# A change to a kernel

A Trainium2 kernel in raw Bass. Each change is traced through the code before it is run; then its result is given, and at the end why.

## The inputs

From the reference program:

~~~python
D_MODEL = 1024
BATCH = 1
SEQ = 128
DEPTH = 1
DEC_BATCH = 1
DEC_SEQ = 512
PAST_LEN = 256
GRID_W = 64
HG_WIDTH = D_MODEL // 2
HG_DK = 128
HG_HEADS = HG_WIDTH // HG_DK
HG_DV = HG_WIDTH // HG_HEADS
HY_WIDTH = D_MODEL - HG_WIDTH
N_IN = 5 * HG_WIDTH + 3 * HY_WIDTH
CHUNK = 64
CONV_W = 3
D_FF = 2816
HY_BANDS = 16
HY_EMB = 1 + 2 * HY_BANDS
HY_ORDER = 64
HY_TARGET = 1e-2
HY_FAST = 0.3
HY_SLOW = 1.5
EPS = 1e-6
kernel_name = "hybrid_hgrn2_hyena_diffusion_step"
F32 = jnp.float32
_drawn_inputs = setup_inputs
def setup_inputs(seed: int = 0) -> dict:
    key = jax.random.key(seed)
    ks = jax.random.split(key, 32)
    n = lambda k, s, sc: jax.random.normal(k, s, F32) * sc
    D = D_MODEL
    return {
        "x_prompt": n(ks[0], (BATCH, SEQ, D), 1.0),
        "x_sample": n(ks[1], (DEC_BATCH, DEC_SEQ, D), 1.0),
        "state_hgrn": n(ks[2], (DEC_BATCH, DEPTH, 2, HG_HEADS, HG_DK, HG_DV), 0.5),
        "c": n(ks[3], (DEC_BATCH, D), 1.0),
        "c_ctx": n(ks[4], (D,), 1.0),
        "w_in": n(ks[5], (DEPTH, D, N_IN), D ** -0.5),
        "w_out": n(ks[6], (DEPTH, D, D), D ** -0.5),
        "ada_w": n(ks[7], (DEPTH, D, 6 * D), 0.5 * D ** -0.5),
        "ada_b": n(ks[8], (DEPTH, 6 * D), 0.02),
        "norm1_w": 1.0 + n(ks[9], (DEPTH, D), 0.05),
        "norm2_w": 1.0 + n(ks[10], (DEPTH, D), 0.05),
        "hg_lb_fwd": n(ks[11], (DEPTH, HG_WIDTH), 1.0),
        "hg_lb_bwd": n(ks[12], (DEPTH, HG_WIDTH), 1.0),
        "hg_norm_w": 1.0 + n(ks[13], (DEPTH, HG_WIDTH), 0.05),
        "hy_conv_w": n(ks[14], (DEPTH, CONV_W, 3 * HY_WIDTH), 0.6),
        "hy_w1": n(ks[15], (DEPTH, HY_EMB, HY_ORDER), HY_EMB ** -0.5),
        "hy_b1": n(ks[16], (DEPTH, HY_ORDER), 0.1),
        "hy_freq1": 1.0 + n(ks[17], (DEPTH, HY_ORDER), 0.05),
        "hy_w2": n(ks[18], (DEPTH, HY_ORDER, HY_ORDER), HY_ORDER ** -0.5),
        "hy_b2": n(ks[19], (DEPTH, HY_ORDER), 0.1),
        "hy_freq2": 1.0 + n(ks[20], (DEPTH, HY_ORDER), 0.05),
        "hy_w3": n(ks[21], (DEPTH, HY_ORDER, 2 * HY_WIDTH), HY_ORDER ** -0.5),
        "hy_d": n(ks[22], (DEPTH, HY_WIDTH), 1.0),
        "hy_norm_w": 1.0 + n(ks[23], (DEPTH, HY_WIDTH), 0.05),
        "ffn_w_up": n(ks[24], (DEPTH, D, 2 * D_FF), D ** -0.5),
        "ffn_conv_w": n(ks[25], (DEPTH, CONV_W, 2 * D_FF), 0.6),
        "ffn_w_down": n(ks[26], (DEPTH, D_FF, D), D_FF ** -0.5),
        "final_norm_w": 1.0 + n(ks[27], (D,), 0.05),
    }
def setup_inputs(seed=0):
    import zlib
    import numpy as np
    out = dict(_drawn_inputs(seed))
    spreads = {}
    factors = {'state_hgrn': 8.0,
     'norm2_w': 4.025,
     'hg_norm_w': 8.0,
     'hy_b1': 8.0,
     'hy_freq1': 8.0,
     'hy_b2': 7.586,
     'hy_freq2': 8.0,
     'hy_norm_w': 5.827}
    for name, (base, spread) in spreads.items():
        noise = np.random.default_rng([zlib.crc32(name.encode()), seed]).standard_normal(out[name].shape)
        drawn = base * np.exp(spread * noise) if base else spread * noise
        out[name] = __import__('jax').numpy.asarray(drawn.astype(out[name].dtype))
    for name, factor in factors.items():
        out[name] = (out[name] * factor).astype(out[name].dtype)
    return out
~~~

## The kernel

This version passes the check below. Parts that the changes do not touch are left out, as marked.

~~~python
import math
from contextlib import ExitStack
import numpy as np
import concourse.bass as bass
from concourse import mybir
F32 = mybir.dt.float32
F32R = mybir.dt.float32r
U32 = mybir.dt.uint32
U8 = mybir.dt.uint8
ALU = mybir.AluOpType
ACT = mybir.ActivationFunctionType
AX = mybir.AxisListType
P = 128
D = 1024
KD = D // P
TS, TP = 512, 128
T = TS + TP
# ... lines 18 to 25 left out
HEADS = 4
HW = 512
NC = HW // P
# ... lines 29 to 55 left out
for _g in range(HEADS):
# ... lines 57 to 179 left out
    c["masks"] = np.stack([((i >> (l + 1)) == (j >> (l + 1))) & ((i >> l) != (j >> l))
                           for l in range(LEVELS)], 1).astype(np.uint32)
    order = np.concatenate([np.arange(0, TS, 2), np.arange(1, TS, 2)])
    def feats(L, pos):
        t = np.linspace(0.0, 1.0, L, dtype=np.float32)[pos]
        bands = np.linspace(1e-4, 15, 16, dtype=np.float32)
        ang = (np.float32(2.0 * math.pi) * pos[:, None].astype(np.float32) * bands[None, :] / np.float32(L)).astype(np.float32)
        return t, np.concatenate([t[:, None], np.cos(ang), np.sin(ang)], 1)
    ts, fs = feats(TS, order)
    tp, fp = feats(TP, np.arange(TP))
    f = np.concatenate([fs, fp]).T.astype(np.float32).reshape(NEMB, NT, P)
    c["feats"] = np.ascontiguousarray(f[:, list(SIDES[0] + SIDES[1])].reshape(NEMB, 2 * SIDE))
    deltas = np.abs(np.linspace(math.log(1e-2) / 1.5, math.log(1e-2) / 0.3, HW, dtype=np.float32))
    dec = np.exp(-np.concatenate([ts, tp])[:, None] * deltas[None, :]).astype(np.float32)
    c["decay"] = np.ascontiguousarray(dec.reshape(NT, P, HW).transpose(1, 0, 2))
    th = math.pi * (2 * np.arange(TS // 2) + 1) / (2 * TS)
    n = order.reshape(2, 2, P)
    def tab(shift):
        a = n[..., None] * th if not shift else (n[..., None] + 0.5) * th
        return np.stack([np.cos(a), np.sin(a)], 0)
    c["ktab"] = np.ascontiguousarray(tab(0).transpose(3, 0, 1, 2, 4).astype(np.float32))
    c["utab"] = np.ascontiguousarray(tab(1).transpose(3, 0, 1, 2, 4).astype(np.float32))
    inv = tab(1).reshape(2, 2, 2 * P, 2, P) / TS
    c["itab"] = np.ascontiguousarray(inv.transpose(4, 3, 0, 1, 2).astype(np.float32))
    tg = math.pi * (2 * np.arange(TP) + 1) / (2 * TP)
    m = np.arange(TP)
    k = np.stack([np.cos(m[:, None] * tg), np.sin(m[:, None] * tg)], 1)
    u = np.stack([np.cos((m[:, None] + 0.5) * tg), np.sin((m[:, None] + 0.5) * tg)], 1)
    v = (u.transpose(2, 1, 0)) / TP
    c["ptab"] = np.ascontiguousarray(np.stack([k, u, v], 1).astype(np.float32))
    return c
def ap(t, offset, dims):
    base = t[:]
    return bass.AP(tensor=base.tensor, offset=offset, ap=[base.ap[0], *[list(d) for d in dims]])
def build(nc, io):
    ctx = ExitStack()
    def sb(stack, name, shape, dt=F32):
        return stack.enter_context(nc.sbuf_tensor(name, [P, *shape], dt))
    sems = {}
    def sem(name):
        if name not in sems:
            sems[name] = ctx.enter_context(nc.semaphore(name))
        return sems[name]
    with ctx:
        raw = sb(ctx, "raw", [RING, UNIT])
        lead = ExitStack()
        sb(lead, "below_hi", [2, UNIT])
        lead_hi = sb(lead, "lead_hi", [2, UNIT])
        sb(lead, "below_lo", [2, UNIT])
        lead_lo = sb(lead, "lead_lo", [2, UNIT])
        lead.close()
        w_hi = sb(ctx, "w_hi", [SPLITS, UNIT], F32R)
        w_lo = sb(ctx, "w_lo", [SPLITS, UNIT], F32R)
        h_hi = sb(ctx, "h_hi", [KD, T], F32R)
        h_lo = sb(ctx, "h_lo", [KD, T], F32R)
        vec = sb(ctx, "vec", [NVEC])
# ... lines 236 to 241 stand in the diff
        bound = sb(ctx, "bound", [5, 2 * NC])
        stat = sb(ctx, "stat", [3, 2, NT])
        rhy = sb(ctx, "rhy", [3, NT])
        knorm = sb(ctx, "knorm", [2, 2 * NC])
        mid = ExitStack()
        ends = ExitStack()
        grow2 = sb(ends, "grow2", [2, D])
        fnw = sb(ends, "fnw", [D])
        tmix = sb(ends, "tmix", [D])
        ends.close()
        kspec = sb(mid, "kspec", [2, 2, 2, HW])
        kspec_p = sb(mid, "kspec_p", [2, HW])
        early = ExitStack()
        xin = sb(early, "xin", [NT, D])
        hfull = sb(early, "hfull", [2, T])
        feats = sb(early, "feats", [2 * SIDE])
        w1 = sb(early, "w1", [NHID])
        w2 = sb(early, "w2", [NHID])
        hcol = sb(early, "hcol", [4])
        w3 = sb(early, "w3", [2 * HW])
        w3sd = sb(early, "w3sd", [2, HW])
        hid = sb(early, "hid", [2, SIDE])
        arg = sb(early, "arg", [2, SIDE])
        decay = sb(early, "decay", [NT, HW])
        filt = sb(early, "filt", [2, NT, HW])
        size = sb(early, "size", [2, HW])
        ktab = sb(early, "ktab", [2, 2, 2, 2 * P])
        ptab_k = sb(early, "ptab_k", [2, TP])
        row_e = sb(early, "row_e", [HW])
        part = sb(early, "part", [2, HW])
        early.close()
        heads_v = ExitStack()
        o_hg = sb(heads_v, "o_hg", [NC, T])
        vtok = sb(heads_v, "vtok", [NT, HW])
        heads_v.close()
        turned = ExitStack()
        sb(turned, "below_ut", [NC, T])
        ut = sb(turned, "ut", [NT, HW])
        turned.close()
        x1 = sb(mid, "x1", [2, NT, HW])
        wide = ExitStack()
        x2 = sb(wide, "x2", [NC, CONV])
        u_hy = sb(wide, "u_hy", [NC, T])
        hg = ExitStack()
        masks = sb(hg, "masks", [LEVELS, P], U8)
        KK = sb(hg, "KK", [2, T])
        kc = sb(hg, "kc", [2, T])
        qs = sb(hg, "qs", [T])
        TT = [sb(hg, "TT", [2 * T]), sb(hg, "TU", [T])]
        QQ = sb(hg, "QQ", [2, T])
        state0 = sb(hg, "state0", [2, HEADS, P])
        kdiag = kc[:, 1, :]
        scores = sb(hg, "scores", [T])
        ktok = sb(hg, "ktok", [2, 4, P])
        states = sb(hg, "states", [2, 3, P])
        newst = sb(hg, "newst", [2, P])
# ... lines 298 to 326 left out
        ps = ctx.enter_context(nc.psum_tensor("ps", [P, 8, 512], F32))
# ... lines 328 to 330 left out
        def banks(b, n=T, off=0):
            return ap(ps, b * 512 + off, [(1, n)])
        def linker(eng, own):
            count = {}
            def link(ins, name=None):
                name = name or own
                count[name] = count.get(name, 0) + 1
                ins.then_inc(sem(name), 1)
                eng.wait_ge(sem(name), count[name])
# ... lines 340 to 355 left out
        def step_at(n):
            return divmod(n - FIRST_STEP, STEPS) if 2 * HEAD_TILES <= n < FIRST_STEP + HEADS * STEPS else None
# ... lines 358 to 387 left out
        FIRST_TURN = FIRST_STEP + HEADS * STEPS
# ... lines 389 to 399 left out
        block = ctx.enter_context(nc.Block())
        @block.sync
        def _(eng):
# ... lines 403 to 411 left out
                for r in range(r0, r1):
                    if r >= RING:
                        kind, *which = STREAM[r - RING]
                        if kind == "ada":
                            eng.wait_ge(sem("ada_used"), 2 * which[0] + which[1] // 2 + 1)
                        else:
                            eng.wait_ge(sem("hi_ready"), which[0] + 1)
                            eng.wait_ge(sem("lo_ready"), which[0] + 1)
                    kind, *which = STREAM[r]
                    if kind == "ada" and which[0] < ADA_EARLY:
                        load_pair(raw[:, r % RING, :], *which, f"raw_in{r % RING}")
                        continue
                    s, half = ada_source(*which) if kind == "ada" else weight_source(*which)
                    load(raw[:, r % RING, :], io["slots"][s, :, half * UNIT:(half + 1) * UNIT], f"raw_in{r % RING}")
            load(feats[0:NEMB, :], io["feats"], "ld_filt")
            load(w1[0:NEMB, :], io["hy_w1"][0], "ld_filt")
            fetch(0, 4)
            for i in range(NT):
                load(xin[:, i, :], x_rows(i), f"ld_x{i}")
            fetch(4, 5)
            for q in range(PIECES):
                load_pair(apart(q), APART, q, f"ld_apart{q}")
            fetch(5, len(STREAM))
            stores = [(i, cols) for i in range(NT) for cols in y_parts(i)]
            for n, (i, cols) in enumerate(stores):
                eng.wait_ge(sem("y_ready"), n + 1)
                dst = io["y_sample"][0][i * P:(i + 1) * P, :] if i < TS // P else io["y_prompt"][0]
                load(dst.rearrange("t (n c) -> t n c", c=HW)[:, cols, :], x1[:, cols, i, :], "stored")
            eng.wait_ge(sem("stored"), 16 * len(stores))
            eng.wait_ge(sem("state_stored"), 16 * HEADS)
        @block.gpsimd
        def _(eng):
            def load(dst, src, name):
                eng.dma_start(dst, src).then_inc(sem(name), 16)
            def store_state(h):
                eng.wait_ge(sem("new_states"), h + 1)
                load(io["new_state"][0, 0].rearrange("d h k w -> h k d w")[h], newst[:, :, :], "state_stored")
            def gate_out(which):
                eng.wait_ge(sem("mod_ready"), ADA_ORDER.index(5 + 6 * which) + 1)
                col = (2 + 3 * which) * KD
                for s in range(2):
                    eng.dma_start(gates[which, s].rearrange("(k p) -> p k", p=P), mod[:, col:col + KD, s],
                                  allow_slow_non_contiguous=True).then_inc(sem("gate_out"), 16)
            load(vec[:, :], io["vec"], "ld_vec")
            for rows in (slice(0, NHID), slice(NHID, P)):
                load(w3[rows, :], io["hy_w3"][0], "ld_w3")
            load(decay[:, :, :], io["decay"], "ld_decay")
            load(ident[:, :], io["ident"], "ld_ident")
            load(ktab[:, :, :, :, :], io["ktab"], "ld_ktab")
            load(ptab_k[:, :, :], io["ptab"][:, 0], "ld_ktab")
            total = feats[:, 0:HW]
            for n in range(1, NT - 1):
                eng.wait_ge(sem("size_max"), n + 1)
                if n > 1:
                    eng.wait_ge(sem("size_added"), n - 1)
                nc.gpsimd.tensor_tensor(total, total, sizes(n)[:, 0, :], ALU.add).then_inc(sem("size_added"), 1)
            eng.wait_ge(sem("h_split"), KD)
# ... lines 469 to 481 stand in the diff
            eng.wait_ge(sem("hy_conv"), 3 * NC)
            eng.wait_ge(sem("gate_out"), 4 * 16)
            load(grow1[:, :, :], gates[0].partition_broadcast(P), "ld_gate1")
            eng.wait_ge(sem("udft"), 4)
            load(tab[:, :].rearrange("p (a b c d) -> p a b c d", a=2, b=2, c=2), io["itab"], "ld_tab")
            for n in range(2):
                cols = slice(n * HW, (n + 1) * HW)
                eng.wait_ge(sem("raw_gated"), n + 1)
                eng.dma_start(x1[:, n, 0:NT - 1, :], io["x_sample"][0].rearrange("(i p) c -> p i c", p=P)[:, :, cols],
                              accum_op=ALU.add).then_inc(sem("ld_res"), 16)
                eng.dma_start(x1[:, n, NT - 1, :], io["x_prompt"][0][:, cols], accum_op=ALU.add).then_inc(sem("ld_res"), 16)
            eng.wait_ge(sem("zspec_ready"), 3)
            load(grow2[:, :, :], gates[1].partition_broadcast(P), "ld_gate2")
            load(fnw[:, :], io["final_norm_w"].partition_broadcast(P), "ld_fnw")
        @block.scalar
        def _(eng):
            link = linker(eng, "act_own")
            A = nc.scalar.activation
            def split_hi(n):
                if n >= NU:
                    return
                src = arrived(eng, ("weight", n))
                if n >= SPLITS:
                    unit_free(eng, n - SPLITS)
                elif n >= 2:
                    eng.wait_ge(sem("ada_used"), 2 * APART + 2)
                A(w_hi[:, n % SPLITS, :], src, ACT.Copy).then_inc(sem("hi_ready"), 1)
            def spread(src, pad, half, name):
                if half == 0:
                    A(pad[:, 1:1 + 5 * PADROW].rearrange("p (r c) -> p r c", c=PADROW)[:, :, 0:GRID],
                      src.rearrange("p (r c) -> p r c", c=GRID), ACT.Copy).then_inc(sem(name), 1)
                else:
                    A(pad[:, 1 + 5 * PADROW:1 + PADS].rearrange("p (r c) -> p r c", c=PADROW)[:, :, 0:GRID],
                      src[:, 0:3 * GRID].rearrange("p (r c) -> p r c", c=GRID), ACT.Copy)
                    A(pad[:, 1 + PADS:1 + CONV], src[:, 3 * GRID:HT], ACT.Copy).then_inc(sem(name), 1)
            def ada_row(e):
                eng.wait_ge(sem("ada_used"), 2 * e + 2)
                if e:
                    eng.wait_ge(sem("ada_cols"), e)
                A(ada_buffer(e), ps[:, ADA_BANK[e], :], ACT.Copy).then_inc(sem("ada_row"), 1)
            def row_norm(which, i, x, junk):
                link(A(junk, x, ACT.Square, accum_out=stat[:, which, 0, i:i + 1]))
                A(stat[:, which, 1, i:i + 1], stat[:, which, 0, i:i + 1], ACT.Sqrt, scale=1.0 / D,
                  bias=eps[:, :]).then_inc(sem("norm_ready"), 1)
            def modulate(k):
                m = mod_col(k)
                eng.wait_ge(sem("gain_ready"), k // 2 + 1)
                eng.wait_ge(sem("h_turned"), k + 1)
                if k >= 2:
                    eng.wait_ge(sem("h_split"), k - 1)
                A(hfull[:, k % 2, 0:TS], ps[:, x_bank(k), :], ACT.Identity,
                  scale=gain[:, 0, k, 0:1], bias=mod[:, m, 0:1])
                A(hfull[:, k % 2, TS:T], x_prompt(k), ACT.Identity,
                  scale=gain[:, 0, k, 1:2], bias=mod[:, m, 1:2]).then_inc(sem("h_full"), 1)
            for rows in (slice(0, NHID), slice(NHID, P)):
                eng.dma_start(hcol[rows, :], io["vec"][0:NHID, VEC["b1"]:VEC["b1"] + 4]).then_inc(sem("ld_hcol"), 16)
                eng.dma_start(w2[rows, :], io["hy_w2"][0]).then_inc(sem("ld_hid"), 16)
            eng.wait_ge(sem("ones_ready"), 3)
            eng.wait_ge(sem("ld_vec"), 16)
            A(silu_c[:, :, 0], v("c", 0, KD), ACT.Silu)
            A(silu_c[:, :, 1], v("c_ctx", 0, KD), ACT.Silu).then_inc(sem("silu_c"), 1)
            A(stat[:, 2, 0, 0:1], eps[:, :], ACT.Sin)
            for i in range(2):
                eng.wait_ge(sem("arg_ready"), i + 1)
                A(hid[:, i, :], arg[:, 1, :], ACT.Sin, scale=-TURN).then_inc(sem("hid_ready"), 1)
# ... lines 547 to 550 left out
                row_norm(0, i, xin[:, i, :], ap(kspec_p, 0, [(1, D)]))
            def take_odd(n):
                cs = spectrum(n)[1]
                eng.wait_ge(sem("kdft"), n + 1)
                if n >= 2:
                    eng.wait_ge(sem("kspec_ready"), n - 1)
                A(part[:, cs, :], ps[:, 4 + 2 * cs + 1, :], ACT.Copy).then_inc(sem("kodd"), 1)
            def tap_abs(n):
                eng.wait_ge(sem("taps_ready"), n + 1)
                if n >= 2:
                    eng.wait_ge(*size_free(n))
                A(sizes(n), filt[:, :, TAP_ORDER[n], :], ACT.Abs).then_inc(sem("abs_ready"), 1)
            ada_row(0)
            norm1(0)
            norm1(1)
            norm1(2)
            take_odd(0)
            norm1(3)
            norm1(4)
            take_odd(1)
            split_hi(0)
            modulate(0)
            modulate(1)
            take_odd(2)
            tap_abs(0)
            tap_abs(1)
            ada_row(1)
            tap_abs(2)
            tap_abs(3)
            take_odd(3)
            tap_abs(4)
            split_hi(1)
            ada_row(2)
            eng.wait_ge(sem("tap_summed"), 1)
            A(ap(arg, 0, [(1, HW)])[0:2 * GROUP], ps[0:2 * GROUP, 1, :], ACT.Copy).then_inc(sem("sums_row"), 1)
            for k in range(2, 6):
                modulate(k)
            ada_row(3)
            modulate(6)
            modulate(7)
            split_hi(2)
            split_hi(3)
            eng.wait_ge(sem("kspec_ready"), 5)
            def step(h, j):
                if j < KTURN - 1:
                    eng.wait_ge(sem("k_next"), 8 * h + j + 1)
                    if j:
                        eng.wait_ge(sem("head_steps"), h * STEPS + j)
                    A(kc[:, j % 2, :], ap(KK, 0, [(2 << j, T >> (j + 1)), (T + (1 << j), 2), (1, 1 << j)]),
                      ACT.Copy).then_inc(sem("kc_ready"), 1)
                if j == KTURN:
                    eng.wait_ge(sem("head_steps"), h * STEPS + KTURN + 1)
                    eng.wait_ge(sem("ada_cols"), ADA_EARLY + 2 * h + 1)
                    A(ktok[:, :, :, :], banks(4, 2 * 512), ACT.Copy).then_inc(sem("ktok_ready"), 1)
                if j == OUT:
                    eng.wait_ge(sem("head_steps"), h * STEPS + OUT + 1)
# ... lines 607 to 613 stand in the diff
            def first_steps():
                split_hi(8)
                for j in range(HEAD_STEPS):
                    step(0, j)
                    if j == 1:
                        split_hi(9)
                for i in range(NT):
                    eng.wait_ge(sem("v_bank"), i + 1)
                    A(vtok[:, i, :], ps[:, V_BANKS[i], :], ACT.Copy).then_inc(sem("v_ready"), 1)
            for n in range(NH):
                if n == 2 * HEAD_TILES:
                    first_steps()
                if n > FIRST_TURN:
                    take_u(n - FIRST_TURN - 1)
                kind, i = TILES[n // 2]
                half = n % 2
                c0 = half * HT
                src = ps[:, half_bank(n), 0:HT]
                for unit in ahead(n):
                    split_hi(unit)
                if n in ADA_TURN:
                    ada_row(ADA_TURN[n])
                eng.wait_ge(sem("half_made"), n + 1)
                if kind == "q":
                    if i:
                        eng.wait_ge(sem("head_steps"), (i - 1) * STEPS + DIAG + 1)
                    A(qs[:, c0:c0 + HT], src, ACT.Silu).then_inc(sem("half_free"), 1)
                elif kind == "g":
                    if i:
                        eng.wait_ge(sem("heads_done"), i)
                    A(gs[:, c0:c0 + HT], src, ACT.Silu).then_inc(sem("half_free"), 1)
                elif kind in ("ff", "fb"):
                    d = int(kind == "ff")
                    if i:
                        eng.wait_ge(sem("scores_taken"), (i - 1) * 8 + 8)
                        eng.wait_ge(sem("head_steps"), (i - 1) * STEPS + KTURN + 1)
                    A(TT[0][:, d * T + c0:d * T + c0 + HT], src, ACT.Sigmoid)
                    A(KK[:, 1 - d, c0:c0 + HT], src, ACT.Sigmoid, scale=-1.0).then_inc(sem("half_free"), 1)
                else:
                    at = HY_TILES.index(i)
                    if at < 2:
                        eng.wait_ge(sem("pad_zero"), 1)
                    else:
                        eng.wait_ge(sem("hy_conv"), at - 1)
                    spread(src, padm[:, at % 2, :], half, "half_free")
                if step_at(n):
                    step(*step_at(n))
            take_u(4)
            eng.wait_ge(sem("state_stored"), 16 * HEADS)
            for m in range(2):
                for cs in range(2):
                    n = 2 * m + cs
                    eng.wait_ge(sem("udft"), n + 1)
                    if m:
                        eng.wait_ge(sem("uspec_ready"), n - 1)
                    A(prod[:, cs, 0, :], ps[:, UDFT_BANKS[m][2 * cs + 1], :], ACT.Copy).then_inc(sem("uodd"), 1)
                if m == 0:
                    split_hi(UNIT_WOUT + LEAD)
            eng.wait_ge(sem("udft"), 5)
            A(Up[:, :, :], banks(UDFT_PROMPT, 2 * 512), ACT.Copy).then_inc(sem("up_ready"), 1)
# ... lines 674 to 679 left out
            for c in range(NC):
# ... lines 681 to 683 left out
                A(ap(zc, 0, [(1, 2), (GRID, ROWS), (2, GRID // 2)]),
                  ps[:, Z_BANKS[c % 2][0], :].rearrange("p (e r c) -> p e r c", e=2, r=ROWS), ACT.Copy,
                  scale=knorm[:, 1, c:c + 1]).then_inc(sem("z_taken"), 1)
                eng.wait_ge(sem("zp_made"), c + 1)
                A(zc[:, TS:T], ps[:, Z_BANKS[c % 2][1], 0:TP], ACT.Copy,
                  scale=knorm[:, 1, NC + c:NC + c + 1]).then_inc(sem("z_ready"), 1)
# ... lines 690 to 695 left out
            A(rhy[:, 1, :], rhy[:, 0, :], ACT.Sqrt, scale=1.0 / HW, bias=eps[:, :]).then_inc(sem("rms_ready"), 1)
# ... lines 697 to 699 left out
            def scale_tile(i):
# ... lines 701 to 703 left out
                A(xn[:, i % 2, :].rearrange("p (n c) -> p n c", c=HW), x1[:, :, i, :], ACT.Copy,
                  scale=stat[:, 1, 1, i:i + 1]).then_inc(sem("xn_ready"), 1)
            def modulate_tile(i):
# ... lines 707 to 709 left out
                for k in range(KD // 2 if i in SHARED else KD):
                    if k % 4 == 0:
                        eng.wait_ge(sem("x_turned"), 2 * i + k // 4 + 1)
                    last = A(hf2[:, i % 2, k * P:(k + 1) * P], ps[:, TURN_BANKS[i] + k // 4, k % 4 * P:(k % 4 + 1) * P],
                             ACT.Identity, scale=gain[:, 1, k, s:s + 1], bias=mod[:, 3 * KD + k, s:s + 1])
# ... lines 715 to 745 left out
                    if n >= NH + 2:
                        take_half(n, t, gv, half)
                    n += 1
                    if half and gv == 0:
                        eng.wait_ge(sem("fconv"), 2 * t + 1)
                        A(cf[:, 0, :], cf[:, 0, :], ACT.Silu).then_inc(sem("silu_done"), 1)
                    elif half:
                        eng.wait_ge(sem("act_ready"), t + 1)
                        if r and f == 0:
                            eng.wait_ge(sem("down_made"), 2 * r * NT)
                        A(a_hi[:, f, :], actf[:, :], ACT.Copy).then_inc(sem("ahi_ready"), 1)
                    if half:
                        split_hi(unit + LEAD_FFN)
                        unit += 1
                t0 += nf
                for k in range(nf):
                    split_hi(unit + LEAD_FFN)
                    unit += 1
            for i in range(NT):
                eng.wait_ge(sem("down_added"), 4 * NT + i + 1)
                link(A(ap(cf, 0, [(1, HW)]), x1[:, 0, i, :], ACT.Square, accum_out=stat[:, 2, 0, i:i + 1]))
                link(A(stat[:, 0, 0, i:i + 1], stat[:, 2, 0, i:i + 1], ACT.Identity, scale=1.0 / D, bias=eps[:, :]))
            for i in range(NT):
                eng.wait_ge(sem("down_added"), 5 * NT + i + 1)
                link(A(ap(cf, 0, [(1, HW)]), x1[:, 1, i, :], ACT.Square, accum_out=stat[:, 0, 1, i:i + 1]))
                A(stat[:, 2, 1, i:i + 1], stat[:, 0, 1, i:i + 1], ACT.Sqrt, scale=1.0 / D,
                  bias=stat[:, 0, 0, i:i + 1]).then_inc(sem("norm_ready"), 1)
        @block.vector
        def _(eng):
            link = linker(eng, "dve_own")
            V = nc.vector
            def split_lo(n):
                if n >= NU:
                    return
                r = PLACE["weight", n]
                eng.wait_ge(sem("hi_ready"), n + 1)
                if n >= SPLITS:
                    unit_free(eng, n - SPLITS)
                elif n >= 2:
                    eng.wait_ge(sem("ada_used"), 2 * APART + 2)
                V.tensor_tensor(w_lo[:, n % SPLITS, :], raw[:, r % RING, :],
                                w_hi[:, n % SPLITS, :].bitcast(F32), ALU.subtract).then_inc(sem("lo_ready"), 1)
            def split_h(k):
                buf = hfull[:, k % 2, :]
                eng.wait_ge(sem("h_full"), k + 1)
                link(V.tensor_copy(h_hi[:, k, :], buf))
                link(V.tensor_tensor(h_lo[:, k, :], buf, h_hi[:, k, :].bitcast(F32), ALU.subtract), "h_split")
            def split_tile(i):
                buf, cols = hf2[:, i % 2, :].rearrange("p (k t) -> p k t", t=P), slice(i * P, (i + 1) * P)
                eng.wait_ge(sem("h_full"), KD + i + 1)
                link(V.tensor_copy(h_hi[:, :, cols], buf))
                link(V.tensor_tensor(h_lo[:, :, cols], buf, h_hi[:, :, cols].bitcast(F32), ALU.subtract), "h_split")
            def conv(pad, out, taps, name=None):
                link(V.tensor_scalar(out, pad[:, 1:1 + CONV], taps[1], None, ALU.mult))
                link(V.scalar_tensor_tensor(out=out, in0=pad[:, 0:CONV], scalar=taps[0], in1=out,
                                            op0=ALU.mult, op1=ALU.add))
                link(V.scalar_tensor_tensor(out=out, in0=pad[:, 2:2 + CONV], scalar=taps[2], in1=out,
# ... lines 803 to 808 stand in the diff
            link(V.tensor_tensor(bound[:, 0, :], lb, lb, ALU.subtract), "bound_in")
            a, q = arg[:, 0, :], arg[:, 1, :]
            for i in range(2):
                if i == 0:
                    eng.wait_ge(sem("ld_hcol"), 32)
                    fr = ap(hcol, 1, [(2, 2)])
                    link(V.tensor_scalar(fr, fr, 0.5 / math.pi, None, ALU.mult))
                eng.wait_ge(sem("hid_made"), i + 1)
                if i:
                    eng.wait_ge(sem("hid_ready"), i)
                link(V.tensor_scalar(a, banks(0, SIDE), hcol[:, 2 * i:2 * i + 1], hcol[:, 2 * i + 1:2 * i + 2], ALU.add, ALU.mult))
                link(V.tensor_scalar(q, a, 12582912.0, None, ALU.add))
                link(V.scalar_tensor_tensor(out=q, in0=q, scalar=12582912.0, in1=a, op0=ALU.subtract, op1=ALU.subtract), "arg_ready")
                if i == 0:
                    eng.wait_ge(sem("ld_w3"), 32)
                    V.tensor_tensor(w3sd[:, 0, :], w3[:, 0:HW], w3[:, HW:2 * HW], ALU.add)
                    link(V.tensor_tensor(w3sd[:, 1, :], w3[:, 0:HW], w3[:, HW:2 * HW], ALU.subtract), "w3_ready")
            def sum_groups(e):
                b = ADA_ORDER[e]
                cols = mod[:, 4 * b:4 * b + 4, :]
                eng.wait_ge(sem("ada_cols"), e + 1)
                link(V.tensor_reduce(cols, ap(ps, ADA_BANK[e] * 512, [(P, 4), (1, 2), (GROUP, GROUPS)]), AX.X, ALU.add), "ada_taken")
                if e < ADA_EARLY:
                    cols = ap(mod, 8 * e, [(4, 2), (2, 2), (1, 2)])
                    add = ap(vec, VEC["ada_b"] + 2 * e, [(KD, 2), (1, 2), (0, 2)])
                else:
                    add = ap(vec, VEC["ada_b"] + 4 * b, [(1, 4), (0, 2)])
                link(V.tensor_tensor(cols, cols, add, ALU.add), "mod_ready")
            def gain_pair(e):
                link(V.scalar_tensor_tensor(out=gain[:, 0, 2 * e:2 * e + 2, :], in0=mod[:, 4 * e + 2:4 * e + 4, :], scalar=1.0,
                                            in1=ap(vec, VEC["norm1"] + 2 * e, [(1, 2), (0, 2)]),
                                            op0=ALU.add, op1=ALU.mult), "gain_ready")
            def make_gain(which, norm):
                scale = mod[:, (3 * which + 1) * KD:(3 * which + 2) * KD, :]
                link(V.scalar_tensor_tensor(out=gain[:, which, :, :], in0=scale, scalar=1.0,
                                            in1=ap(vec, VEC[norm], [(1, KD), (0, 2)]),
                                            op0=ALU.add, op1=ALU.mult), "gain_ready")
            def damp(n):
                i = TAP_ORDER[n]
                if n == 0:
                    eng.wait_ge(sem("ld_decay"), 16)
                eng.wait_ge(sem("taps_made"), n + 1)
                b = tap_banks(n)
                link(V.tensor_tensor(filt[:, :, i, :], ps[:, b:b + 2, :],
                                     ap(decay, i * HW, [(0, 2), (1, HW)]), ALU.mult), "taps_ready")
            def tap_size(n):
                two = sizes(n)
                eng.wait_ge(sem("abs_ready"), n + 1)
                link(V.tensor_tensor(two[:, 0, :] if n else feats[:, 0:HW], two[:, 0, :], two[:, 1, :], ALU.max), "size_max")
            def scale_x(i):
                eng.wait_ge(sem("norm_ready"), i + 1)
                link(V.reciprocal(stat[:, 0, 1, i:i + 1], stat[:, 0, 1, i:i + 1]))
                link(V.tensor_scalar(xin[:, i, :], xin[:, i, :], stat[:, 0, 1, i:i + 1], None, ALU.mult), "x_scaled")
            def make_knorm():
                eng.wait_ge(sem("sums_turned"), 1)
                link(V.tensor_scalar(knorm[:, 0, :].rearrange("p (s c) -> p s c", s=2), ap(ps, 512, [(GROUP, 2), (P, NC)]),
                                     EPS, None, ALU.add))
                link(V.reciprocal(knorm[:, 1, :], knorm[:, 0, :]), "knorm_ready")
# ... lines 867 to 878 left out
            link(V.reciprocal(bound[:, 2, :], bound[:, 1, :]))
# ... lines 880 to 910 left out
            split_h(5)
            sum_groups(3)
            gain_pair(3)
            split_h(6)
            split_h(7)
            split_lo(2)
            split_lo(3)
            def bound_gates(h, d):
                t0 = TT[0][:, (1 - d) * T:(2 - d) * T]
                fb = NC * d + h
                link(V.tensor_scalar(t0, t0, bound[:, 4, fb:fb + 1], bound[:, 3, fb:fb + 1], ALU.mult, ALU.add))
                link(V.tensor_scalar(KK[:, d, :], KK[:, d, :], bound[:, 4, fb:fb + 1], None, ALU.mult),
                     "k_next" if d else None)
            def start_head(h):
                link(V.tensor_tensor(kdiag, KK[:, 0, :], KK[:, 1, :], ALU.add))
                if h:
                    eng.wait_ge(sem("head_steps"), (h - 1) * STEPS + OUT + 1)
                link(V.scalar_tensor_tensor(out=QQ[:, :, :], in0=ap(qs, 0, [(0, 2), (1, T)]), scalar=SCALE,
                                            in1=ap(TT[0], 0, [(T, 2), (1, T)]), op0=ALU.mult, op1=ALU.mult), "qk_next")
            def pass_k(h, j):
                if not LEVEL0 <= j < KTURN:
                    return
                l = j - LEVEL0
                s, t = 1 << l, TT[l % 2]
                nb, n = T // (2 * s), T // s
                both = ap(KK, 0, [(2 * s, nb), (T + s, 2), (1, s)])
                eng.wait_ge(sem("kc_ready"), LEVELS * h + l + 1)
                link(V.tensor_tensor(both, both, ap(t, n + 1, [(2, nb), (-n - 1, 2), (0, s)]), ALU.mult), "k_next")
            def take_level(h, j):
                if j == DIAG:
                    eng.wait_ge(sem("head_steps"), h * STEPS + j + 1)
                    link(V.scalar_tensor_tensor(out=scores[:, :], in0=banks(score_bank(h, j)), scalar=SCALE,
                                                in1=ap(ident, 0, [(0, NT), (1, P)]), op0=ALU.mult, op1=ALU.mult), "scores_taken")
                    return
                l = j - LEVEL0
                s = 1 << l
                nb, n = T // (2 * s), T // s
                t, t2 = TT[l % 2], TT[(l + 1) % 2]
                both = [(2 * s, nb), (T + s, 2), (1, s)]
                eng.wait_ge(sem("head_steps"), h * STEPS + j + 1)
                link(V.tensor_tensor(ap(QQ, 0, both), ap(QQ, 0, both), ap(t, 1, [(2, nb), (n - 1, 2), (0, s)]), ALU.mult), "qk_next")
                link(V.tensor_tensor(ap(t2, 0, [(nb, 2), (1, nb)]), ap(t, 0, [(n, 2), (2, nb)]),
                                     ap(t, 1, [(n, 2), (2, nb)]), ALU.mult))
                link(V.copy_predicated(scores[:, :], ap(masks, l * P, [(0, NT), (1, P)]), banks(score_bank(h, j))), "scores_taken")
            def make_states(h):
                eng.wait_ge(sem("head_steps"), h * STEPS + KV + 1)
                t7 = TT[LEVELS % 2]
                for d in range(2):
                    for n in range(3):
                        c = n if d == 0 else 3 - n
                        at = (0, 1, 2)[n] if d == 0 else 2 - n
                        idx = c if d == 0 else c - 1
                        prev = state0[:, d, h, :] if n == 0 else states[:, d, at - 1 if d == 0 else at + 1, :]
                        col = (NT + c) if d == 0 else c
                        link(V.scalar_tensor_tensor(out=states[:, d, at, :], in0=prev, scalar=t7[:, col:col + 1],
                                                    in1=ps[:, 4 + d, idx * P:(idx + 1) * P], op0=ALU.mult, op1=ALU.add))
                if h:
# ... lines 968 to 975 stand in the diff
            def step(h, j):
                if j < KTURN:
                    take_level(h, j)
                elif j == KV:
                    make_states(h)
                elif j == NORM:
                    finish_head(h)
            eng.wait_ge(sem("ld_hg"), 32)
            link(V.tensor_copy(masks[:, :, :], ap(QQ, 0, [(P, LEVELS), (1, P)]).bitcast(U32)))
            link(V.memset(ap(padm, 0, [(PAD, 2), (PADROW, ROWS + 1)]), 0.0))
            link(V.memset(ap(padm, PAD - 1, [(PAD, 2), (1, 1)]), 0.0), "pad_zero")
            for n in range(NH):
                kind, i = TILES[n // 2]
                if step_at(n):
                    pass_k(*step_at(n))
                for unit in ahead(n):
                    split_lo(unit)
                if n in ADA_SUM:
                    e = ADA_SUM[n]
                    sum_groups(e)
                    if ADA_ORDER[e] == FINE[1]:
                        make_gain(1, "norm2")
                if n % 2 and kind in ("ff", "fb"):
                    eng.wait_ge(sem("half_free"), n + 1)
                    bound_gates(i, int(kind == "fb"))
                if step_at(n):
                    step(*step_at(n))
                if n % 2 and kind == "fb":
                    start_head(i)
                if n == 2 * HEAD_TILES - 1:
                    split_lo(8)
                    for j in range(HEAD_STEPS):
                        pass_k(0, j)
                        step(0, j)
                        if j == 1:
                            split_lo(9)
                if n % 2 and kind == "hy":
                    eng.wait_ge(sem("half_free"), n + 1)
                    c, what = divmod(i, 3)
                    taps = [v("hy_conv", (w * 3 + what) * NC + c) for w in range(3)]
                    out = cv[:, :] if what == 1 else x2[:, c, :]
                    conv(padm[:, HY_TILES.index(i) % 2, :], out, taps, "hy_conv")
                    if what == 1:
                        link(V.tensor_tensor(rows64(u_hy[:, c, 0:TS]), grid(x2, c * CONV), grid(cv, 0), ALU.mult))
                        link(V.tensor_tensor(u_hy[:, c, TS:T], x2[:, c, PADS:CONV], cv[:, PADS:CONV], ALU.mult), "u_ready")
            eng.wait_ge(sem("state_stored"), 16 * HEADS)
            def join_u(m):
                for cs in range(2):
                    eng.wait_ge(sem("uodd"), 2 * m + cs + 1)
                    even, odd = ps[:, UDFT_BANKS[m][2 * cs], :], prod[:, cs, 0, :]
                    link(V.tensor_tensor(U[:, m, 0, cs, :], even, odd, ALU.add))
                    link(V.tensor_tensor(U[:, m, 1, 1 - cs, :], even, odd, ALU.subtract), "uspec_ready")
            def multiply(m):
                C, S = U[:, m, :, 0, :], U[:, m, :, 1, :]
                Kr, Ks = kspec[:, m, :, 0, :], kspec[:, m, :, 1, :]
                r, t = prod[:, 0, :, :], prod[:, 1, :, :]
                link(V.tensor_tensor(r, C, Kr, ALU.mult))
# ... lines 1033 to 1043 left out
            link(V.tensor_copy(h_hi[:, 0:NC, :], o_hg[:, :, :]))
            link(V.tensor_tensor(h_lo[:, 0:NC, :], o_hg[:, :, :], h_hi[:, 0:NC, :].bitcast(F32), ALU.subtract), "heads_split")
# ... lines 1046 to 1092 left out
            eng.wait_ge(sem("rms_ready"), HEADS + 1)
            link(V.reciprocal(rhy[:, 2, :], rhy[:, 1, :]))
# ... lines 1095 to 1106 left out
            def norm_row(i):
                eng.wait_ge(sem("norm_ready"), NT + i + 1)
                link(V.reciprocal(stat[:, 1, 1, i:i + 1], stat[:, 1, 1, i:i + 1]), "norm_used")
# ... lines 1110 to 1144 left out
            def final_norm(i):
# ... lines 1146 to 1148 left out
                link(V.reciprocal(stat[:, 2, 1, i:i + 1], stat[:, 2, 1, i:i + 1]))
# ... lines 1150 to 1191 left out
        def _(eng):
# ... lines 1193 to 1360 left out
            def step(h, j):
                if j == DIAG:
                    eng.wait_ge(sem("qk_next"), 8 * h + 1)
                    if h:
                        eng.wait_ge(sem("rms_ready"), h)
# ... lines 1366 to 1405 left out
                elif j == NORM:
                    eng.wait_ge(sem("osq_ready"), h + 1)
                    mm(ps[:, 4, :], ones[:, :], o_hg[:, h, 0:TS], start=True, stop=True)
                    last = mm(ps[:, 5, 0:TP], ones[:, :], o_hg[:, h, TS:T], start=True, stop=True)
# ... lines 1410 to 1467 left out
            for n in range(NH):
# ... lines 1469 to 1485 left out
                if n == FIRST_TURN:
                    eng.wait_ge(sem("u_ready"), NC)
                    eng.wait_ge(sem("rms_ready"), HEADS)
                if n == FIRST_TURN + 2:
                    eng.wait_ge(sem("heads_done"), HEADS)
# ... lines 1491 to 1686 left out
OUTS = [("y_prompt", (1, TP, D)), ("y_sample", (1, TS, D)), ("new_state", (1, 1, 2, HEADS, P, P))]
# ... lines 1688 to 1704 left out
~~~

## The check

Each version is built for the chip and then run in the instruction-level simulator with its race detector on. The run must end, and the outputs must be finite and agree with the reference within bounds. A version can fail by a data race, a semaphore race, a deadlock, NaN or inf, wrong values, a read of memory that it has not written, or a refusal by the build. The simulator fills memory that was never written with NaN and refuses most reads of bytes that still belong to an earlier tile. The race detector takes semaphore waits and drains, with what follows from them, as order. Queue order serves between TensorE's matmuls and transposes, except in the row-tile case below; on another engine it does not order a compute instruction's write after an earlier compute instruction's read, whatever the distance. It also counts as data races, when nothing orders them, two engines on one PSUM bank and 32-partition quadrant, reads included; two matmuls from different row tiles of one tiling mode into one bank and quadrant; and two Pool instructions in which different Q7 cores both read or both write the same 16 partitions, the cores being counted from each operand's start partition. A wait on an engine's compute instruction covers its earlier compute instructions. Most reads of SBUF or PSUM bytes last written under another tensor's name are refused, padding included.

## Change 1, to the kernel above

~~~diff
--- before.py
+++ after.py
@@ -236,6 +236,7 @@
         ident = sb(ctx, "ident", [P])
         ones = sb(ctx, "ones", [P])
         eps = sb(ctx, "eps", [1])
+        power = sb(ctx, "power", [1])
         silu_c = sb(ctx, "silu_c", [KD, GROUP])
         mod = sb(ctx, "mod", [6 * KD, 2])
         gain = sb(ctx, "gain", [2, KD, 2])
@@ -469,13 +470,19 @@
             eng.wait_ge(sem("kspec_ready"), 5)
             load(ap(QQ, 0, [(P, LEVELS), (1, P)]).bitcast(U32), io["masks"], "ld_hg")
             load(state0[:, :, :, :], io["state_hgrn"][0, 0].rearrange("d h k w -> k d h w"), "ld_hg")
-            gate_out(0)
+            def rms(h):
+                eng.wait_ge(sem("rms_ready"), h + 1)
+                nc.gpsimd.tensor_tensor(o_hg[:, h, :], o_hg[:, h, :], ap(power, 0, [(0, T)]), ALU.pow).then_inc(sem("rms_made"), 1)
             for h in range(HEADS - 1):
                 store_state(h)
+                rms(h)
+                if h == 0:
+                    gate_out(0)
             eng.wait_ge(sem("head_steps"), (HEADS - 1) * STEPS + KTURN + 1)
             eng.wait_ge(sem("scores_taken"), HEADS * 8)
             load(tab[:, :].rearrange("p (a b c d) -> p a b c d", a=2, b=2, c=2), io["utab"], "ld_tab")
             store_state(HEADS - 1)
+            rms(HEADS - 1)
             eng.wait_ge(sem("head_steps"), HEADS * STEPS)
             load(ptab[:, :, :, :], io["ptab"][:, 1:3], "ld_ptab")
             gate_out(1)
@@ -607,7 +614,7 @@
                     A(o_hg[:, h, :], banks(6), ACT.Square).then_inc(sem("osq_ready"), 1)
                 if j == NORM:
                     eng.wait_ge(sem("head_steps"), h * STEPS + NORM + 1)
-                    A(o_hg[:, h, :], banks(4), ACT.Sqrt, scale=1.0 / P, bias=eps[:, :]).then_inc(sem("rms_ready"), 1)
+                    A(o_hg[:, h, :], banks(4), ACT.Identity, scale=1.0 / P, bias=eps[:, :]).then_inc(sem("rms_ready"), 1)
             def take_u(i):
                 eng.wait_ge(sem("u_turned"), i + 1)
                 A(ut[:, i, :], ps[:, U_BANKS[i], :], ACT.Copy).then_inc(sem("ut_ready"), 1)
@@ -803,6 +810,7 @@
                                             op0=ALU.mult, op1=ALU.add), name)
             V.memset(ones[:, :], 1.0).then_inc(sem("ones_ready"), 1)
             V.memset(silu_c[:, :, :], 0.0).then_inc(sem("ones_ready"), 1)
+            V.memset(power[:, :], -0.5)
             V.memset(eps[:, :], EPS).then_inc(sem("ones_ready"), 1)
             eng.wait_ge(sem("ld_vec"), 16)
             lb = v("lb_f", 0, 2 * NC)
@@ -968,8 +976,7 @@
                     eng.wait_ge(sem("state_stored"), 16 * h)
                 link(V.tensor_copy(newst[:, :, :], ap(ps, 4 * 512 + 3 * P, [(512, 2), (1, P)])), "new_states")
             def finish_head(h):
-                eng.wait_ge(sem("rms_ready"), h + 1)
-                link(V.reciprocal(o_hg[:, h, :], o_hg[:, h, :]))
+                eng.wait_ge(sem("rms_made"), h + 1)
                 link(V.scalar_tensor_tensor(out=o_hg[:, h, :], in0=banks(6), scalar=v("hg_norm", h),
                                             in1=o_hg[:, h, :], op0=ALU.mult, op1=ALU.mult))
                 link(V.tensor_tensor(o_hg[:, h, :], o_hg[:, h, :], gs[:, :], ALU.mult), "heads_done")
~~~

### Trace

1. The diff in order.
 - `power = sb(ctx, "power", [1])`: 4 bytes per partition, after `eps`.
 - Pool stream: adds `rms(h)`, which waits `rms_ready`, runs `pow` on `o_hg[:, h, :]` in place with `power` broadcast over T = 640, and increments `rms_made`. `gate_out(0)` moves from before the loop to after `rms(0)`. `rms(HEADS - 1)` is added after the last `store_state`.
 - ScalarE, `j == NORM`: `ACT.Sqrt` becomes `ACT.Identity`, with the same banks 4 and 5, scale, bias and `rms_ready` increment.
 - VectorE prologue: `V.memset(power[:, :], -0.5)` with no increment, before the `eps` memset.
 - `finish_head`: drops `wait_ge(rms_ready, h + 1)` and the reciprocal, and waits `rms_made >= h + 1`.

2. Space. Growth is one word plus any padding. Later `ctx`, `mid`, `early` and `hg` buffers all shift together, and `lead` sits before it, so the overlays keep their relative places. The total cannot be formed from the printed lines.

3. Is `power` written before Pool reads it? The memset carries no increment, but the next VectorE instruction is `V.memset(eps[:, :], EPS).then_inc(sem("ones_ready"), 1)`, the third increment. ScalarE runs `eng.wait_ge(sem("ones_ready"), 3)` in its prologue, long before any NORM step. A wait on an engine's compute instruction covers its earlier compute instructions, so `power` is ordered before ScalarE's `rms_ready` increment, and Pool's `wait_ge(sem("rms_ready"), h + 1)` inherits that. The bytes belong to `power` alone.

4. Is the Pool operation legal? All operands are SBUF fp32: `o_hg[:, h, :]` is [128, 640], and `ap(power, 0, [(0, T)])` is [128, 640] with step 0. No PSUM operand reaches GpSimd, whose absence of any PSUM port the Trainium skill states in "PSUM — Partial Sum Buffer"; bank 4 is still read by ScalarE. The Trainium skill does not list which ALU operations Pool's two-input instruction takes, so `ALU.pow` there is the one unsettled legality point. The same engine already runs `tensor_tensor(total, total, ..., ALU.add)`, which establishes the form though not the operation.

5. Values. Old: sqrt(sum/128 + eps), then reciprocal. New: sum/128 + eps by Identity, then in0 to the power in1 = -0.5. These are equal mathematically. Sum is a sum of squares from `ACT.Square`, so the base is at least about EPS, positive: no NaN and no division by zero. The later product, banks 6 times `hg_norm` times `o_hg`, is unchanged.

6. Ordering on `o_hg[:, h]`. ScalarE Square writes it (`osq_ready`). TensorE waits `osq_ready` and reads it in the NORM matmuls. ScalarE waits `head_steps` h*STEPS+NORM+1 and overwrites it, incrementing `rms_ready`. Pool waits `rms_ready` h+1 and rewrites it, incrementing `rms_made`. VectorE waits `rms_made` h+1 and reads and writes. Every link is a semaphore on completion. Heads 0, 1 and 3 use distinct slices, so Pool's four instructions do not meet. The Pool instruction starts at partition 0 on both inputs and output, so core k touches only partitions 16k to 16k+15; the cross-core hazard described in "GPSIMD Engine Reference" needs another core's partitions and does not arise. `rms_made` has one incrementer and values 1 to 4.

7. Does removing VectorE's direct `rms_ready` wait uncover something? It ordered the read of `banks(6)` (banks 6 and 7) after ScalarE's Square and after TensorE's OUT matmuls. `rms_made` h+1 implies `rms_ready` h+1, so the same facts follow. TensorE's own guard, `wait_ge(sem("rms_ready"), h)` at DIAG, still marks the ScalarE read of banks 4 and 5 complete. `rms_ready` still counts four head increments, then the `rhy` one, so `HEADS + 1` on VectorE holds. The removed reciprocal was linked on `dve_own`, whose count is built at trace time.

8. Can Pool deadlock in the first trip? Pool: `store_state(0)` waits `new_states` 1, from `make_states(0)`. `rms(0)` waits `rms_ready` 1. VectorE reaches KV before NORM: OUT must use the states and NORM uses OUT's squares, though the constants are left out. Hence `new_states` 1 does not depend on `finish_head(0)`, and `rms_made` 1 needs nothing after `finish_head(0)` on VectorE.

9. Does the moved `gate_out(0)` block `rms(1)`? It waits `mod_ready` at `ADA_ORDER.index(5) + 1`, from VectorE's `sum_groups`. In the passing version `store_state(0)` stood behind this wait, and `make_states(1)` waits `state_stored` 16. So that `sum_groups` already precedes `make_states(1)` in VectorE order, hence also `finish_head(1)`, the first VectorE instruction now needing Pool past `gate_out(0)`. Nor does `sum_groups` sitting after `finish_head(0)` hurt, since `rms(0)` runs before `gate_out(0)`. `store_state(1)` still follows it as before.

10. Middle and last trips. h = 1: `store_state(1)` then `rms(1)`. `make_states(2)` waits `state_stored` 32, which needs only `rms(0)` ahead of it on Pool. h = 3: Pool passes `rms(2)`, then waits `head_steps` 3*STEPS+KTURN+1 and `scores_taken` 32, both before head 3's KV on their engines; it issues the `tab` load without waiting for it, then `store_state(3)`, then `rms(3)`, needing `rms_ready` 4. `finish_head(3)` is the only waiter, and its predecessors on VectorE do not need `rms_made` 4. The following `head_steps` HEADS*STEPS wait is met by TensorE's NORM of head 3, itself before `rms_ready` 4.

11. Consumers of `gate_out`: `wait_ge(sem("gate_out"), 4 * 16)`, with two DMAs per call, 32 + 32 = 64. The wait is for the full total, so the moved call does not create an ambiguous count. `mod` columns 16 to 23 are settled by the `mod_ready` wait, and other groups write other columns.

12. Weighing. No race, cycle or value change was found. The riskiest access is Pool's in-place rewrite of `o_hg`, closed by `wait_ge(sem("rms_ready"), h + 1)` before and `wait_ge(sem("rms_made"), h + 1)` after; the remaining doubt is the build's acceptance of `pow` on Pool. The forecast is a pass.

Verdict before the run: it passes the check (chance of passing: 85 in 100).

### Result

The version passed the check. It also gave the right result on a Trainium2 chip.

## Why change 1 passed

A near version deadlocked:

~~~text
DeadlockException: Deadlock detected!
simulate(): machine quiescent with 27 timeline(s) still parked — deadlock:
  Core 0: DVE waits for PL, PL waits for DVE.
  Core 0: DVE is stuck at I-2227 (TensorScalarPtr, kernel.py:979): rms_made (Sem135) is 0 and must be >= 1. PL I-516 (TensorTensor, kernel.py:476) would add 1, but comes 3 instructions after I-511, where PL is stuck; 3 more instructions would add to it.
  Core 0: PL is stuck at I-511 (DMACopy, kernel.py:454): mod_ready (Sem131) is 5 and must be >= 6. DVE I-2250 (TensorTensor, kernel.py:843) would add 1, but comes 13 instructions after I-2227, where DVE is stuck; 6 more instructions would add to it.
[cut]
~~~

From that version to this one:

~~~diff
--- before.py
+++ after.py
@@ -471,5 +471,4 @@
             load(ap(QQ, 0, [(P, LEVELS), (1, P)]).bitcast(U32), io["masks"], "ld_hg")
             load(state0[:, :, :, :], io["state_hgrn"][0, 0].rearrange("d h k w -> k d h w"), "ld_hg")
-            gate_out(0)
             def rms(h):
                 eng.wait_ge(sem("rms_ready"), h + 1)
@@ -478,11 +477,13 @@
                 store_state(h)
                 rms(h)
+                if h == 0:
+                    gate_out(0)
             eng.wait_ge(sem("head_steps"), (HEADS - 1) * STEPS + KTURN + 1)
             eng.wait_ge(sem("scores_taken"), HEADS * 8)
             load(tab[:, :].rearrange("p (a b c d) -> p a b c d", a=2, b=2, c=2), io["utab"], "ld_tab")
             store_state(HEADS - 1)
+            rms(HEADS - 1)
             eng.wait_ge(sem("head_steps"), HEADS * STEPS)
             load(ptab[:, :, :, :], io["ptab"][:, 1:3], "ld_ptab")
-            rms(HEADS - 1)
             gate_out(1)
             eng.wait_ge(sem("hy_conv"), 3 * NC)
~~~

Pool is a single in-order stream, so the new `rms(h)` makes VectorE wait behind every wait in front of it there. `finish_head` now waits `rms_made` at h + 1, and Pool also waits on VectorE, through `mod_ready` in `gate_out(0)`. The rule, from the code and the message: nothing ahead of `rms(0)` on Pool may need an increment that VectorE issues after `finish_head(0)`.

The near version broke it by keeping `gate_out(0)` before the loop. Pool stuck at I-511, the first DMACopy of `gate_out(0)`, with `mod_ready` 5 of 6. The sixth increment is VectorE's I-2250, 13 instructions after I-2227, where `finish_head(0)` waited for `rms_made` 1. The `rms_made` increment belongs to Pool's I-516, behind I-511.

Here `if h == 0:` puts `gate_out(0)` after `rms(0)`, so `rms_made` 1 no longer stands behind the wait for the sixth `mod_ready`. VectorE then passes `finish_head(0)` and reaches the sixth `mod_ready`. `gate_out(0)` now delays `store_state(1)` and `rms(1)`; `finish_head(1)` comes later on VectorE than that `sum_groups`.

The old kernel could keep `gate_out(0)` first because `finish_head` waited on ScalarE's `rms_ready` and did its own reciprocal. The near version also issued `rms(HEADS - 1)` after the `HEADS * STEPS` wait; whether that alone would hang is not run.

The trace in hindsight. The forecast was right. Steps 8 and 9 decided it: `rms_made` 1 needs nothing after `finish_head(0)`, and the moved `gate_out(0)` needs only an increment ahead of `finish_head(1)`.

Step 6 is incomplete, leaving out head 2, in "Heads 0, 1 and 3 use distinct slices": the four slices are those of heads 0, 1, 2 and 3. Step 10 is false in "needs only `rms(0)` ahead of it on Pool": for `store_state(1)`, `store_state(0)`, `rms(0)` and `gate_out(0)` are all ahead.

Steps 8 and 10 rest on the step constants and step 11 on `ADA_ORDER`, all left out. The doubt of step 4 is settled: the build accepted `ALU.pow` on Pool, and the chip's result was right.

To carry over. When work that one engine waits for moves onto another engine's in-order stream, list every wait already standing ahead of it there, and check that none needs an increment which the waiting engine issues after its new wait.
